# A change to a kernel

A Trainium2 kernel in Tile. Each change is traced through the code before it is run; then its result is given, and at the end why.

## The inputs

From the reference program:

~~~python
D_MODEL = 1024
BATCH = 1
SEQ = 1024
DEPTH = 1
MLA_HEADS = 8
Q_LORA = 256
KV_LORA = 128
QK_NOPE = 64
QK_ROPE = 32
V_HEAD = 64
QK_HEAD = QK_NOPE + QK_ROPE
ROPE_THETA = 10000.0
Q_BLOCK = 128
M_HEADS = 4
M_HEAD = 128
M_WIDTH = M_HEADS * M_HEAD
CONV_K = 5
CHUNK = 128
FFN_DIM = 2816
EPS = 1e-6
IN_SPLITS = (Q_LORA, KV_LORA, QK_ROPE, M_WIDTH, M_WIDTH, 4 * M_HEADS, D_MODEL, D_MODEL)
IN_DIM = Q_LORA + KV_LORA + QK_ROPE + 2 * M_WIDTH + 4 * M_HEADS + 2 * D_MODEL
kernel_name = "hybrid_mla_mlstm_macaron_block"
~~~

The reference program's inputs, by name, type and shape:

~~~text
x: float32 [1, 1024, 1024]
positions: int32 [1, 1024]
ffn1_norm_w: float32 [1, 1024]
ffn1_w_gate: float32 [1, 1024, 2816]
ffn1_w_up: float32 [1, 1024, 2816]
ffn1_w_down: float32 [1, 2816, 1024]
mix_norm_w: float32 [1, 1024]
w_in: float32 [1, 1024, 3504]
q_a_norm_w: float32 [1, 256]
w_uq: float32 [1, 256, 768]
kv_a_norm_w: float32 [1, 128]
w_uk: float32 [1, 128, 512]
w_uv: float32 [1, 128, 512]
q_norm_w: float32 [1, 96]
k_norm_w: float32 [1, 96]
w_branch_a: float32 [1, 512, 1024]
conv_w: float32 [1, 5, 512]
conv_b: float32 [1, 512]
w_mq: float32 [1, 4, 128, 128]
w_mk: float32 [1, 4, 128, 128]
w_mv: float32 [1, 4, 128, 128]
b_igate: float32 [1, 8]
b_fgate: float32 [1, 8]
m_norm_w: float32 [1, 512]
m_skip: float32 [1, 512]
w_branch_b: float32 [1, 512, 1024]
w_out: float32 [1, 1024, 1024]
ffn2_norm_w: float32 [1, 1024]
ffn2_w_gate: float32 [1, 1024, 2816]
ffn2_w_up: float32 [1, 1024, 2816]
ffn2_w_down: float32 [1, 2816, 1024]
final_norm_w: float32 [1, 1024]
~~~

## The kernel

This version passes the check below. Parts that the changes do not touch are left out, as marked.

~~~python
import math
from functools import partial
from itertools import chain
from contextlib import ExitStack
import concourse.bass as bass
import concourse.tile as tile
from concourse import mybir
from concourse.masks import make_identity
from concourse._compat import with_exitstack
F32 = mybir.dt.float32
F32R = mybir.dt.float32r
I32 = mybir.dt.int32
# ... lines 13 to 15 left out
PSUM = bass.MemoryType.PSUM
DRAM = bass.MemoryType.DRAM
P = 128
S = 1024
D = 1024
NT = S // P
KT = D // P
FF = 2816
NF = FF // P
EPS = 1e-6
H = 8
DH = 96
MH = 4
NSM = 432
# ... lines 30 to 41 left out
def f32(ap):
    return ap.bitcast(F32)
@with_exitstack
def block_kernel(ctx, tc, a, out):
    nc = tc.nc
    const = ctx.enter_context(tc.tile_pool(name="const", bufs=1))
    rawp = ctx.enter_context(tc.tile_pool(name="raw", bufs=2))
    nscr = ctx.enter_context(tc.tile_pool(name="nscr", bufs=2))
    small = ctx.enter_context(tc.tile_pool(name="small", bufs=3))
    spool = partial(tc.tile_pool, reuse_waits="tile")
    dram = ctx.enter_context(tc.tile_pool(name="dram", bufs=1, space=DRAM))
# ... lines 53 to 61 left out
    x_d = dram.tile([S, D], F32, name="x_d")
    x2_d = dram.tile([S, D], F32, name="x2_d")
    qk_d = dram.tile([S, 2 * H * DH], F32, name="qk_d")
    v_d = dram.tile([S, 512], F32, name="v_d")
    ga_d = dram.tile([D, S], F32, name="ga_d")
    gb_d = dram.tile([D, S], F32, name="gb_d")
    bm_d = dram.tile([512, S], F32, name="bm_d")
    mw_d = dram.tile([2, 64, P], F32, name="mw_d")
    def mm3(ps, wH, wL, mH, mL, start, stop):
        nc.tensor.matmul(ps, wH, mH, start=start, stop=False)
        nc.tensor.matmul(ps, wH, mL, start=False, stop=False)
        nc.tensor.matmul(ps, wL, mH, start=False, stop=stop)
    def row_bc(dst, src):
        n = src.shape[0]
        nc.sync.dma_start(out=dst, in_=src.rearrange("(o n) -> o n", o=1).broadcast_to([P, n]))
# ... lines 77 to 84 left out
    def raw_tile():
        return rawp.tile([P, D], F32, name="raw", tag="raw")
    def rms_x(t, w_bc, xn, pool=False):
        ss = small.tile([P, 1], F32, name="ss", tag="ss")
        nc.scalar.activation(out=xn, in_=x[t], func=AF.Square, accum_out=ss)
        rs = rstd_of(mean_eps(ss, 1, 1.0 / D), 1)
        if pool:
            nc.gpsimd.tensor_scalar(out=xn, in0=x[t], scalar1=rs, scalar2=1.0, op0=ALU.mult, op1=ALU.mult)
            nc.gpsimd.tensor_tensor(out=xn, in0=xn, in1=w_bc, op=ALU.mult)
        else:
            nc.vector.scalar_tensor_tensor(out=xn, in0=x[t], scalar=rs, in1=w_bc, op0=ALU.mult, op1=ALU.mult)
        return xn
    def big_tiles(names):
        return [big.tile([P, KT, 512], F32R, name=n, tag=f"big{i}") for i, n in enumerate(names)]
    def norm_weight(src):
        w = big.tile([P, D], F32, name="nw", tag="nw")
        row_bc(w, src)
        return w
# ... lines 103 to 109 stand in the diff
            nc.scalar.activation(out=h, in_=ps, func=AF.Copy)
            nc.vector.tensor_tensor(out=XL[t // 4][:, k:k + 4, c], in0=ps, in1=f32(h), op=ALU.subtract)
    def xn_tile(t):
        if t % 4 < 2:
            return nscr.tile([P, D], F32, name="xn", tag="xn")
        return raw_tile()
    def norm_steps(weight, names):
        st = {"xn": {}}
        def norm(t):
            if t == 0:
                st["w"] = norm_weight(weight)
            st["xn"][t] = rms_x(t, st["w"], xn_tile(t), t in (1, 3, 5))
        def turn(t):
            if t == 0:
                st["X"] = big_tiles(names)
            to_features(t, st["xn"].pop(t), st["X"][0::2], st["X"][1::2])
            return st["X"]
        return norm, turn, st
    last_load = [None]
    def split(H_, L_, src, raw):
        last_load[0] = nc.sync.dma_start(out=raw, in_=src).ins
        nc.scalar.activation(out=H_, in_=raw, func=AF.Copy)
        nc.gpsimd.tensor_tensor(out=L_, in0=raw, in1=f32(H_), op=ALU.subtract)
    def load_cols(pool, src, nk, tag):
        raw = raw_tile()[:, :nk * P].rearrange("p (k f) -> p k f", k=nk)
        H_ = pool.tile([P, KT, P], F32R, name=tag + "H", tag=tag + "H")[:, :nk, :]
        L_ = pool.tile([P, KT, P], F32R, name=tag + "L", tag=tag + "L")[:, :nk, :]
        split(H_, L_, src.rearrange("(k p) f -> p k f", p=P), raw)
        return H_, L_
    def load_rows(pool, src, tag):
        raw = raw_tile()
        H_ = pool.tile([P, D], F32R, name=tag + "H", tag=tag + "H")
        L_ = pool.tile([P, D], F32R, name=tag + "L", tag=tag + "L")
        split(H_, L_, src, raw)
        return H_, L_
# ... lines 145 to 169 stand in the diff
            nc.tensor.matmul(ps, w[0][:, k, :], B[0][:, k, :], start=start and k == 0, stop=False, skip_group_check=True)
            nc.tensor.matmul(ps, w[0][:, k, :], B[1][:, k, :], start=False, stop=False, skip_group_check=True)
            nc.tensor.matmul(ps, w[1][:, k, :], B[0][:, k, :], start=False, stop=stop and k == 3, skip_group_check=True)
    def vsum(R, a, b, op, eng=None):
        s = R.sum()
        o = s if len(a.shape) == 2 else quarter(s)
        (eng or nc.vector).tensor_tensor(out=o, in0=a, in1=b, op=op)
        return o
    def into(eng, out, a, b, op):
        eng.tensor_tensor(out=out, in0=a, in1=b, op=op)
        return out
    class Combined:
# ... lines 182 to 350 stand in the diff
                nc.scalar.activation(out=H_, in_=r, func=AF.Copy)
                nc.vector.tensor_tensor(out=L_, in0=r, in1=f32(H_), op=ALU.subtract)
                return H_, L_
            def one(t, j, hl):
                H_, L_ = hl
                ts_ = slice(t * P, (t + 1) * P)
                for i, (l, r) in enumerate(((H_, H_), (H_, L_), (L_, H_))):
                    nc.tensor.matmul(banks[t], l[:, 0, ts_], r[:, 1, :], start=start and j == 0 and i == 0,
                                     stop=stop and j == n - 1 and i == 2, skip_group_check=True)
            for j in range(n - tails):
                hl = load(j)
                for t in range(4):
                    one(t, j, hl)
                yield j
            rest = [(j, load(j)) for j in range(n - tails, n)]
            for t in range(4):
                for j, hl in rest:
                    one(t, j, hl)
                yield n + t
        def run(*args, each=lambda t: None, step=None, **kw):
            for s in products(*args, **kw):
                if s >= n:
                    each(s - n)
                elif step is not None:
                    step(s)
        lo, hi = slice(0, 512), slice(512, 1024)
        def add(out, a, b):
# ... lines 378 to 402 stand in the diff
        def c12(t):
# ... lines 404 to 410 stand in the diff
            done(t + 4)
        run(4, e, True, True, each=c21, step=step, tails=last)
    cs = const.tile([P, 2, NT, 16], F32, name="cs")
    wcn = const.tile([P, 384], F32, name="wcn")
    wqk = const.tile([P, 2, DH], F32, name="wqk")
# ... lines 416 to 418 left out
    def constants():
        R = raw_tile()
        def part(o, shape):
            n = math.prod(shape)
            v = R[:, o:o + n]
            return v.rearrange("p (a b c) -> p a b c", a=shape[0], b=shape[1]) if len(shape) == 3 else \
                v.rearrange("p (a b) -> p a b", a=shape[0]) if len(shape) == 2 else v
        ang, kf, ki = part(0, (NT, 16)), part(128, (NT, 16)), part(256, (NT, 16)).bitcast(I32)
        r, w_ = part(384, (2, NT, 16)), part(640, (2, NT, 16))
        posf, inv, pos = part(896, (NT,)), part(904, (16,)), part(920, (NT,)).bitcast(I32)
        nc.sync.dma_start(out=pos, in_=a["positions"][0].rearrange("(t p) -> p t", p=P))
        nc.vector.tensor_copy(out=posf, in_=pos)
        for i in range(16):
            nc.gpsimd.memset(inv[:, i:i + 1], float(10000.0 ** (-i / 16)))
        nc.vector.tensor_tensor(out=ang, in0=posf.unsqueeze(2).broadcast_to([P, NT, 16]),
                                in1=inv.unsqueeze(1).broadcast_to([P, NT, 16]), op=ALU.mult)
        nc.vector.tensor_scalar(out=kf, in0=ang, scalar1=1.0 / TWO_PI, scalar2=None, op0=ALU.mult)
        nc.vector.tensor_copy(out=ki, in_=kf)
        nc.vector.tensor_copy(out=kf, in_=ki)
        nc.vector.scalar_tensor_tensor(out=r[:, 1], in0=kf, scalar=-PI_1, in1=ang, op0=ALU.mult, op1=ALU.add)
        nc.vector.scalar_tensor_tensor(out=r[:, 1], in0=kf, scalar=-PI_2, in1=r[:, 1], op0=ALU.mult, op1=ALU.add)
        nc.vector.scalar_tensor_tensor(out=r[:, 1], in0=kf, scalar=-PI_3, in1=r[:, 1], op0=ALU.mult, op1=ALU.add)
        nc.vector.tensor_scalar(out=r[:, 0], in0=r[:, 1], scalar1=PI / 2, scalar2=None, op0=ALU.add)
        nc.vector.tensor_scalar(out=w_, in0=r, scalar1=PI, scalar2=-TWO_PI, op0=ALU.is_gt, op1=ALU.mult)
        nc.vector.tensor_tensor(out=r, in0=r, in1=w_, op=ALU.add)
        nc.vector.tensor_scalar(out=w_, in0=r, scalar1=-PI, scalar2=TWO_PI, op0=ALU.is_lt, op1=ALU.mult)
        nc.vector.tensor_tensor(out=r, in0=r, in1=w_, op=ALU.add)
        nc.vector.tensor_scalar(out=r, in0=r, scalar1=PI_SAFE, scalar2=-PI_SAFE, op0=ALU.min, op1=ALU.max)
        nc.scalar.activation(out=cs, in_=r, func=AF.Sin)
        row_bc(wcn[:, 0:256], a["q_a_norm_w"][0])
        row_bc(wcn[:, 256:384], a["kv_a_norm_w"][0])
        row_bc(wqk[:, 0], a["q_norm_w"][0])
        row_bc(wqk[:, 1], a["k_norm_w"][0])
        nc.vector.tensor_scalar(out=wqk[:, 0], in0=wqk[:, 0], scalar1=float(DH ** -0.5), scalar2=None, op0=ALU.mult)
        row_bc(gbias[:, 0], a["b_igate"][0])
        row_bc(gbias[:, 1], a["b_fgate"][0])
        for j in range(5):
            nc.sync.dma_start(out=mcol[:, j, :], in_=a["conv_w"][0, j].rearrange("(h p) -> p h", p=P))
        for j, n in ((5, "conv_b"), (6, "m_norm_w"), (7, "m_skip")):
            nc.sync.dma_start(out=mcol[:, j, :], in_=a[n][0].rearrange("(h p) -> p h", p=P))
    cosT, sinT = cs[:, 0], cs[:, 1]
    w_in = a["w_in"][0]
    wsm, early = [], {}
    mix_norm, mix_turn, mid = norm_steps(a["mix_norm_w"][0], ["HH0", "HL0", "HH1", "HL1"])
    def load_small(pool):
        for k in range(0, KT, 2):
            raw = raw_tile()[:, :2 * NSM].rearrange("p (k f) -> p k f", k=2)
            rows = w_in[k * P:(k + 2) * P, :].rearrange("(k p) f -> p k f", p=P)
            nc.sync.dma_start(out=raw[:, :, 0:O_M], in_=rows[:, :, 0:O_M])
            nc.sync.dma_start(out=raw[:, :, O_M:NSM], in_=rows[:, :, O_G:O_G + 16])
            wH, wL = [pool.tile([P, 2, NSM], F32R, name="ws" + n, tag=f"ws{n}{k}") for n in "HL"]
            nc.scalar.activation(out=wH, in_=raw, func=AF.Copy)
            nc.gpsimd.tensor_tensor(out=wL, in0=raw, in1=f32(wH), op=ALU.subtract)
            wsm.append((wH, wL))
    def small_cols(t, ps):
        HH, HL = mid["X"][0::2], mid["X"][1::2]
        hf, c = t // 4, slice((t % 4) * P, (t % 4 + 1) * P)
        for k in range(KT):
            mm3(ps[:, :NSM], HH[hf][:, k, c], HL[hf][:, k, c], wsm[k // 2][0][:, k % 2, :], wsm[k // 2][1][:, k % 2, :], k == 0, k == KT - 1)
        return ps
    smallp = ctx.enter_context(ExitStack())
    with ExitStack() as st:
        R = Rolling(st)
# ... lines 482 to 491 stand in the diff
            for t in range(NT):
                x_ = xp.tile([P, D], F32, name="x", tag="x")
                nc.sync.dma_start(out=x_, in_=a["x"][0, t * P:(t + 1) * P, :])
                x.append(x_)
                if t == 0:
# ... lines 497 to 517 stand in the diff
        xhi = xo_st.enter_context(spool(name="xhi", bufs=1))
        x[:] = [(xlo if t < 4 else xhi).tile([P, D], F32, name=f"x{t}") for t in range(NT)]
        def done(t):
            nc.sync.dma_start(out=x_d[t * P:(t + 1) * P, :], in_=x[t])
            mix_norm(t)
# ... lines 523 to 529 stand in the diff
            def step(j):
                if 1 <= j < 5:
                    mix_turn(j - 1)
            return step
        down(R, comb, a["x"][0], 0.5, x, done, between)
        xo_st.close()
    HH, HL = mid["X"][0::2], mid["X"][1::2]
    psum = ctx.enter_context(ExitStack())
    psA = psum.enter_context(spool(name="psA", bufs=4, space=PSUM))
    psB = psum.enter_context(spool(name="psB", bufs=2, space=PSUM))
    loaded = {}
    def in_cols(wcol, o, evac, between=None):
        wH, wL = loaded.pop(o) if o in loaded else load_cols(wcol, w_in[:, o:o + P], KT, "d")
        for hf in range(2):
            if hf and between is not None:
                between()
            ps = psA.tile([P, 512], F32, name="pin", tag="a")
# ... lines 547 to 549 left out
    def gate_cols(wcol, gst, o, dst, f, between=None):
        def evac(hf, ps):
            g = gst.tile([P, 512], F32, name="gst", tag="s")
            nc.scalar.activation(out=g, in_=ps, func=AF.Copy)
            nc.scalar.dma_start(out=dst[f * P:(f + 1) * P, hf * 512:(hf + 1) * 512], in_=g)
        in_cols(wcol, o + f * P, evac, between)
    def gate_halves(wcol, gst, o, dst, f):
        wH, wL = load_cols(wcol, w_in[:, o + f * P:o + (f + 1) * P], KT, "d")
        for hf in range(2):
            ps = psA.tile([P, 512], F32, name="pin", tag="a")
# ... lines 560 to 562 left out
            nc.scalar.activation(out=g, in_=ps, func=AF.Copy)
            nc.scalar.dma_start(out=dst[f * P:(f + 1) * P, hf * 512:(hf + 1) * 512], in_=g)
            yield
    with ExitStack() as st:
        wcol = st.enter_context(spool(name="wcol", bufs=2, side="right"))
        gst = st.enter_context(spool(name="gst", bufs=2, side="right"))
        upp = st.enter_context(spool(name="upp", bufs=3))
        ft = st.enter_context(spool(name="ft", bufs=2))
        ft1 = st.enter_context(spool(name="ft1", bufs=1))
        uq, ukv = [], []
        def load_up():
# ... lines 574 to 577 left out
            ukv.extend(upp.tile([P, 2, 512], F32R, name="ukv" + n, tag="h" + n) for n in "HL")
            raw = raw_tile().rearrange("p (i f) -> p i f", i=2)
# ... lines 580 to 627 left out
        def norm_rope(t, qk):
# ... lines 629 to 638 left out
            for i in range(2):
                rt = ft1.tile([P, 2, 8, 2, 16], F32, name="rt", tag="rt")
                tc_, ts_ = rt[:, 0], rt[:, 1]
                hs = slice(i * 8, (i + 1) * 8)
                for b in range(2):
                    src = qk[:, hs, 64 + 16 * b:80 + 16 * b]
# ... lines 645 to 665 left out
    right = ctx.enter_context(ExitStack())
    wcol = right.enter_context(spool(name="wcol2", bufs=2, side="right"))
    gst = right.enter_context(spool(name="gst2", bufs=2, side="right"))
    with ExitStack() as st:
# ... lines 670 to 674 left out
        G = 64
# ... lines 676 to 714 left out
        def gate_math():
# ... lines 716 to 718 left out
            gi, lf, t1, b_, A_, z = (gtile(n) for n in ("gi", "lf", "t1", "b_", "A_", "z"))
# ... lines 720 to 733 left out
            last = gp.tile([G, 2], F32, name="last")
# ... lines 735 to 748 left out
            rows = gp.tile([1, 3, G], F32, name="rows")
# ... lines 750 to 779 left out
        def cell(h, filler, decay, gT, xc, ot, va, qT, kT):
# ... lines 781 to 811 left out
            C = [None, None]
# ... lines 813 to 826 left out
                        Cn = mc.tile([P, P + 1], F32, name="C", tag=f"C{d}")
# ... lines 828 to 834 left out
            eng = ENG(h)
# ... lines 836 to 865 left out
        ENG = lambda h: nc.vector
        G_B = (0, 1, 2, 4, 8)
        steps = gate_math()
# ... lines 869 to 882 left out
    with ExitStack() as st:
        psA = psT = st.enter_context(spool(name="psT", bufs=4, space=PSUM))
# ... lines 885 to 903 left out
        def prep(h, i, parts=(0, 4)):
            src = tok[h - h % 2, i]
# ... lines 906 to 930 left out
        def turn(pe, PH, PL, j):
# ... lines 932 to 957 left out
        for s in range(N + LEAD + 1):
            if s < N:
# ... lines 960 to 963 left out
                if s == 3:
                    aH, aL, bH, bL = [v.rearrange("p k t -> p (k t)").rearrange("p (j t) -> p j t", j=4)
                                      for v in big_tiles(["aH", "aL", "bH", "bL"])]
                    right.close()
# ... lines 968 to 976 left out
            if 0 <= u < N:
                if u % 2 == 0:
                    P2 = [php.tile([P, NT, 256], F32R, name=n, tag=n) for n in ("PH", "PL")]
                turn(pes.pop(u), P2[0], P2[1], u % 2)
            if todo is not None:
# ... lines 982 to 985 left out
    with ExitStack() as st:
        R = Rolling(st)
        merged = Combined("mo", KT // 2)
        def branch_cols(src, j):
            r = R.raw(4)
            nc.sync.dma_start(out=r, in_=src[:, j * 256:(j + 1) * 256].rearrange("(k p) f -> p k f", p=P))
            return [split_quarter(R, r[:, :, i * P:(i + 1) * P]) for i in range(2)]
        for j in range(KT // 2):
            Wb, Wa = (branch_cols(a[n][0], j) for n in ("w_branch_b", "w_branch_a"))
            merged.put_right(R, j, a["w_out"][0])
            C = []
            for i in range(2):
                fs = slice((2 * j + i) * P, (2 * j + i + 1) * P)
                sg = []
                for src in (gb_d, ga_d):
                    g = nscr.tile([P, S], F32, name="sg", tag="xn")
                    nc.sync.dma_start(out=g, in_=src[fs, :])
                    nc.scalar.activation(out=g, in_=g, func=AF.Sigmoid)
                    sg.append(g)
                for hf in range(2):
                    hs = slice(hf * 512, (hf + 1) * 512)
                    for w, mH, mL, g in ((Wb[i], bH, bL, sg[0]), (Wa[i], aH, aL, sg[1])):
                        p_ = R.bank()
# ... lines 1009 to 1015 stand in the diff
        X2, kept = {}, {}
        xn = {}
        st2 = {}
        xo_st, xr_st, tS = ExitStack(), ExitStack(), ExitStack()
        xlo = xr_st.enter_context(spool(name="xlo2", bufs=1, side="right"))
        xhi = xo_st.enter_context(spool(name="xhi2", bufs=1))
        x[:] = [(xlo if t < 4 else xhi).tile([P, D], F32, name=f"x{t}") for t in range(NT)]
        def done_out(t):
            nc.sync.dma_start(out=x2_d[t * P:(t + 1) * P, :], in_=x[t])
            if t == 0:
                st2["w"] = norm_weight(a["ffn2_norm_w"][0])
# ... lines 1027 to 1051 stand in the diff
        x[:] = [(xlo if t < 4 else xhi).tile([P, D], F32, name=f"x{t}") for t in range(NT)]
        def finish(t):
            if t == 0:
                st2["f"] = norm_weight(a["final_norm_w"][0])
            nc.sync.dma_start(out=out[0, t * P:(t + 1) * P, :], in_=rms_x(t, st2["f"], xn_tile(t)))
        down(R, comb, x2_d, 0.5, x, finish)
# ... lines 1058 to 1061 left out
def kernel(**inputs):
# ... lines 1063 to 1066 left out
    arrays, args = {}, {}
    for name in _INS:
        v = np.ascontiguousarray(inputs[name])
        arrays[f"in_{name}"] = v
        args[name] = nc.dram_tensor(f"in_{name}", v.shape, mybir.dt.from_np(v.dtype), kind="ExternalInput").ap()
    out = nc.dram_tensor("out_0", (1, S, D), F32, kind="ExternalOutput").ap()
    with tile.TileContext(nc, schedule_with_timeline_sim=True) as tc:
        block_kernel(tc, args, out)
    r = run_bass_kernel_spmd(nc, [arrays], core_ids=[0])
    return r.results[0]["out_0"]
~~~

## The check

Each version is built for the chip and then run in the instruction-level simulator with its race detector on. The run must end, and the outputs must be finite and agree with the reference within bounds. A version can fail by a data race, a semaphore race, a deadlock, NaN or inf, wrong values, a read of memory that it has not written, or a refusal by the build. The simulator fills memory that was never written with NaN and refuses most reads of bytes that still belong to an earlier tile. Tile gives a tile its slot at its first write; tiles of one tag take their slots in the order in which the code first writes them, while other ready work may be reordered; a deadlock over slots is found when the kernel is built.

## Change 1, to the kernel above

~~~diff
--- before.py
+++ after.py
@@ -103,7 +103,7 @@
     def to_features(t, xn, XH, XL):
         c = slice((t % 4) * P, (t % 4 + 1) * P)
         for k in range(0, KT, 4):
-            ps = psA.tile([P, 4, P], F32, name="psT", tag="b")
+            ps = psA.tile([P, 4, P], F32, name="psT", tag="b1")
             for i in range(4):
                 nc.tensor.transpose(ps[:, i, :], xn[:, (k + i) * P:(k + i + 1) * P], ident)
             h = XH[t // 4][:, k:k + 4, c]
@@ -145,25 +145,53 @@
     QS = [P, 4, P]
     class Rolling:
         def __init__(self, st):
-            self.rw = st.enter_context(spool(name="rw", bufs=3))
+            self.rw = st.enter_context(spool(name="rw", bufs=4))
             self.wt = st.enter_context(spool(name="wt", bufs=6))
-            self.tp = st.enter_context(spool(name="tp", bufs=16))
-            self.ps = st.enter_context(spool(name="ps8", bufs=8, space=PSUM))
+            self.tp = st.enter_context(spool(name="tp", bufs=8))
+            self.hp = st.enter_context(spool(name="hp", bufs=6))
+            self.ps = st.enter_context(spool(name="ps8", bufs=4, space=PSUM))
+            self.turn = self.next = 0
         def raw(self, n):
             return self.rw.tile([P, n, 1024 // n], F32, name="rw", tag="rw")
+        def ring(self, n):
+            slots = ((self.rw, "rw"),) * 4 + ((rawp, "raw"),) * 2 + ((nscr, "xn"),) * 2
+            pool, tag = slots[self.turn % 8]
+            self.turn += 1
+            return pool.tile([P, n, 1024 // n], F32, name="rw", tag=tag)
         def pair(self):
             return self.wt.tile([P, 2, 512], F32R, name="w", tag="w")
         def sum(self):
             return self.tp.tile([P, 512], F32, name="s", tag="s")
-        def bank(self):
-            return self.ps.tile([P, 512], F32, name="pb", tag="b")
+        def long(self):
+            return self.hp.tile([P, 512], F32, name="h", tag="h")
+        def bank(self, group=None):
+            if group is None:
+                group = self.next = 1 - self.next
+            return self.ps.tile([P, 512], F32, name="pb", tag=f"b{group}")
+    last_of = {}
+    def in_order(fn, *args):
+        traced = nc.cur_bb.bb.instructions
+        last = traced[-1]
+        got = fn(*args)
+        traced = nc.cur_bb.bb.instructions
+        k = len(traced)
+        new = []
+        while k and traced[k - 1] is not last and traced[k - 1].name != last.name:
+            k -= 1
+            new.append(traced[k])
+        for ins in reversed(new):
+            e = str(ins.engine)
+            if e in last_of:
+                tc.add_manual_dep(ins, last_of[e], mybir.DependencyInfo(mybir.DependencyClass.NoSync, mybir.DependencyReason.DATA), reason="in_order")
+            last_of[e] = ins.name
+        return got
     def quarter(v):
         return v.rearrange("p (k f) -> p k f", k=4)
     def split_quarter(R, src):
         w = R.pair()
         H_, L_ = quarter(w[:, 0, :]), quarter(w[:, 1, :])
         nc.scalar.activation(out=H_, in_=src, func=AF.Copy)
-        nc.gpsimd.tensor_tensor(out=L_, in0=src, in1=f32(H_), op=ALU.subtract)
+        nc.vector.tensor_tensor(out=L_, in0=src, in1=f32(H_), op=ALU.subtract)
         return H_, L_
     def product(ps, w, B, start, stop):
         for k in range(4):
@@ -182,169 +210,249 @@
         def __init__(self, name, n):
             self.left = {m: [dram.tile([P, 512], F32, name=f"{name}h{m}_{j}") for j in range(n)] for m in range(1, 8)}
             self.right = {m: [dram.tile([P, 512], F32, name=f"{name}w{m}_{j}") for j in range(n)] for m in range(4, 8)}
+            self.p1 = {(j, i): dram.tile([P, 512], F32, name=f"{name}p{j}_{i}") for j in range(min(n, 3)) for i in range(2)}
             self.n = n
+        def store(self, m, j, v):
+            nc.sync.dma_start(out=self.left[m][j], in_=v)
+        def sums_left(self, R, j, c11, c12, c21, c22):
+            got = {}
+            def one():
+                got[11] = c11
+                if c11 is None:
+                    got[11] = R.long()
+                    nc.sync.dma_start(out=got[11], in_=self.left[1][j])
+                got[1] = vsum(R, c12, c22, ALU.add)
+                self.store(5, j, got[1])
+            def two():
+                got[2] = vsum(R, got[1], got[11], ALU.subtract)
+                self.store(6, j, got[2])
+            def three():
+                self.store(7, j, into(nc.vector, c12, got[11], c12, ALU.subtract))
+            def four():
+                self.store(3, j, into(nc.vector, got[2], c21, got[2], ALU.subtract))
+            return [one, two, three, four]
         def put_left(self, R, j, c11, c12, c21, c22):
-            def put(m, v):
-                nc.sync.dma_start(out=self.left[m][j], in_=v)
-            if c11 is not None:
-                put(1, c11)
-            else:
-                c11 = R.sum()
-                nc.sync.dma_start(out=c11, in_=self.left[1][j])
-            put(2, c21)
-            put(4, c22)
-            s1 = vsum(R, c12, c22, ALU.add)
-            put(5, s1)
-            s2 = vsum(R, s1, c11, ALU.subtract)
-            put(6, s2)
-            put(7, into(nc.vector, c12, c11, c12, ALU.subtract))
-            put(3, into(nc.vector, s2, c21, s2, ALU.subtract))
+            for m, v in ((1, c11), (2, c21), (4, c22)):
+                self.store(m, j, v)
+            for f in self.sums_left(R, j, c11, c12, c21, c22):
+                f()
+        def sums_right(self, rows, j, ring):
+            self.rows = rows
+            r = []
+            def load():
+                for i in range(2):
+                    r.append(ring(2))
+                    nc.sync.dma_start(out=r[i], in_=rows[(2 * j + i) * P:(2 * j + i + 1) * P, :].rearrange("p (h d) -> p h d", h=2))
+            def one():
+                into(nc.vector, r[0][:, 0, :], r[0][:, 1, :], r[0][:, 0, :], ALU.subtract)
+            def two():
+                into(nc.vector, r[0][:, 1, :], r[1][:, 1, :], r[0][:, 1, :], ALU.subtract)
+                nc.sync.dma_start(out=self.right[5][j], in_=r[0][:, 0, :])
+                nc.sync.dma_start(out=self.right[7][j], in_=r[0][:, 1, :])
+            def three():
+                into(nc.vector, r[1][:, 1, :], r[1][:, 1, :], r[0][:, 0, :], ALU.subtract)
+            def four():
+                into(nc.vector, r[1][:, 0, :], r[1][:, 0, :], r[1][:, 1, :], ALU.subtract)
+                nc.sync.dma_start(out=self.right[6][j], in_=r[1][:, 1, :])
+                nc.sync.dma_start(out=self.right[4][j], in_=r[1][:, 0, :])
+            return load, [one, two, three, four]
         def put_right(self, R, j, rows):
-            self.rows = rows
-            r = [R.raw(2) for _ in range(2)]
-            for i in range(2):
-                nc.sync.dma_start(out=r[i], in_=rows[(2 * j + i) * P:(2 * j + i + 1) * P, :].rearrange("p (h d) -> p h d", h=2))
-            b11, b12, b21, b22 = (r[i][:, h, :] for i in range(2) for h in range(2))
-            t1 = vsum(R, b12, b11, ALU.subtract)
-            t2 = vsum(R, b22, t1, ALU.subtract)
-            t3 = vsum(R, b22, b12, ALU.subtract)
-            for m, v in ((5, t1), (6, t2), (7, t3)):
-                nc.sync.dma_start(out=self.right[m][j], in_=v)
-            nc.sync.dma_start(out=self.right[4][j], in_=vsum(R, b21, t2, ALU.subtract))
+            load, steps = self.sums_right(rows, j, R.raw)
+            load()
+            for f in steps:
+                f()
         def right_quarter(self, m, j):
             if m > 3:
                 return self.right[m][j]
             i, h = ((0, 0), (1, 0), (1, 1))[m - 1]
             return self.rows[(2 * j + i) * P:(2 * j + i + 1) * P, h * 512:(h + 1) * 512]
-    def combine_x(R, t, xn, X, T, kept):
+    def combine_x(R, t, xn, X, kept):
         i = t % 4
         c = slice(i * P, (i + 1) * P)
         ps = []
         for k in range(0, KT, 4):
-            p_ = R.bank().rearrange("p (k t) -> p k t", k=4)
+            p_ = R.bank(1).rearrange("p (k t) -> p k t", k=4)
             for n in range(4):
                 nc.tensor.transpose(p_[:, n, :], xn[:, (k + n) * P:(k + n + 1) * P], ident)
             ps.append(p_)
-        def put(dst, src, eng):
+        def put(dst, src):
             nc.scalar.activation(out=dst[0][:, :, c], in_=src, func=AF.Copy)
-            eng.tensor_tensor(out=dst[1][:, :, c], in0=src, in1=f32(dst[0][:, :, c]), op=ALU.subtract)
+            nc.vector.tensor_tensor(out=dst[1][:, :, c], in0=src, in1=f32(dst[0][:, :, c]), op=ALU.subtract)
         if t < 4:
-            put(X["B11"], ps[0], nc.vector)
-            kept[i] = R.sum()
-            nc.scalar.activation(out=quarter(kept[i]), in_=ps[0], func=AF.Copy)
-            put(X["B21"], ps[1], nc.vector)
+            kept[i] = [quarter(R.sum()) for _ in range(2)]
+            for n, v, s in zip(("B11", "B21"), ps, kept[i]):
+                put(X[n], v)
+                nc.scalar.activation(out=s, in_=v, func=AF.Copy)
             return
-        b11 = quarter(kept.pop(i))
-        b22 = quarter(R.sum())
+        b11, b21 = kept.pop(i)
+        b22, t2 = quarter(R.long()), quarter(R.long())
         nc.scalar.activation(out=b22, in_=ps[1], func=AF.Copy)
         t1 = into(nc.vector, b11, ps[0], b11, ALU.subtract)
-        t2 = vsum(R, ps[1], t1, ALU.subtract)
-        t3 = quarter(R.sum())
-        into(nc.vector, t3, b22, ps[0], ALU.subtract)
-        t4 = quarter(R.sum())
-        into(nc.gpsimd, t4, f32(X["B21"][0][:, :, c]), t2, ALU.subtract)
-        into(nc.gpsimd, t4, t4, f32(X["B21"][1][:, :, c]), ALU.add)
-        put(T("T2"), t2, nc.vector)
-        put(T("T1"), t1, nc.gpsimd)
-        put(T("T3"), t3, nc.vector)
-        put(X["B22"], b22, nc.gpsimd)
-        put(T("T4"), t4, nc.gpsimd)
+        into(nc.vector, t2, ps[1], t1, ALU.subtract)
+        put(X["B22"], ps[1])
+        t3 = into(nc.vector, b22, b22, ps[0], ALU.subtract)
+        t4 = into(nc.vector, b21, b21, t2, ALU.subtract)
+        for n, v in (("T1", t1), ("T2", t2), ("T3", t3), ("T4", t4)):
+            put(X[n], v)
     def x_quarters(names):
         big0, big1, big2, big3 = big_tiles(names)
         X = {"B11": (big0[:, 0:4, :], big1[:, 0:4, :]), "B21": (big0[:, 4:8, :], big1[:, 4:8, :]),
              "B22": (big2[:, 4:8, :], big3[:, 4:8, :]), "T1": (big2[:, 0:4, :], big3[:, 0:4, :])}
-        def T(n):
-            return X[n]
-        return X, T
+        return X
     def t_tiles(X, pool, n):
         X[n] = tuple(pool.tile([P, 4, 512], F32R, name=n + s, tag=n + s) for s in "HL")
-    def gate_up(R, X, wg, wu, wd, comb, early, hooks={}):
+    AHEAD = 4
+    def gate_up(R, X, wg, wu, wd, comb, hooks={}):
         saved = {}
-        def first(j, whole):
-            raws, w, bank, p1 = [], [], [], []
+        n = comb.n
+        def load(src, j):
+            ra, rb = R.ring(4), R.ring(4)
+            for kh, r in enumerate((ra, rb)):
+                nc.sync.dma_start(out=r, in_=src[kh * 512:(kh + 1) * 512, j * 256:(j + 1) * 256].rearrange("(k p) f -> p k f", p=P))
+            return ra[:, :, 0:P], rb[:, :, 0:P], ra[:, :, P:256], rb[:, :, P:256]
+        def copy(src):
+            v = R.sum()
+            nc.scalar.activation(out=v, in_=src, func=AF.Copy)
+            return v
+        def silu(v, src):
+            nc.scalar.activation(out=v, in_=src, func=AF.Silu)
+            return v
+        def begin(j):
+            raws, banks, saved[j] = [], [], []
             for src in (wg, wu):
-                if whole:
-                    ra, rb = R.raw(4), R.raw(4)
-                    for kh, r in enumerate((ra, rb)):
-                        nc.sync.dma_start(out=r, in_=src[kh * 512:(kh + 1) * 512, j * 256:(j + 1) * 256].rearrange("(k p) f -> p k f", p=P))
-                    raws.append((ra[:, :, 0:P], rb[:, :, 0:P], ra[:, :, P:256], rb[:, :, P:256]))
+                r = R.raw(8)
+                nc.sync.dma_start(out=r, in_=src[:, j * 256:j * 256 + P].rearrange("(k p) f -> p k f", p=P))
+                raws.append(r)
+            for r in raws:
+                a = R.bank()
+                product(a, split_quarter(R, r[:, 0:4, :]), X["B11"], True, True)
+                p1 = R.long()
+                nc.scalar.activation(out=p1, in_=a, func=AF.Copy)
+                nc.sync.dma_start(out=comb.p1[j, len(saved[j])], in_=p1)
+                saved[j].append(comb.p1[j, len(saved[j])])
+                banks.append(a)
+            for a, r in zip(banks, raws):
+                product(a, split_quarter(R, r[:, 4:8, :]), X["B21"], False, True)
+            g = silu(R.long(), banks[0])
+            nc.sync.dma_start(out=comb.left[1][j], in_=into(nc.vector, g, banks[1], g, ALU.mult))
+        raws, tails = {}, {}
+        def products_of(j, i, h):
+            v = {}
+            def act(key, val, psum=None):
+                if i == 0:
+                    h[key] = silu(R.long(), psum if psum is not None else val)
                 else:
-                    r = R.raw(8)
-                    nc.sync.dma_start(out=r, in_=src[:, j * 256:j * 256 + P].rearrange("(k p) f -> p k f", p=P))
-                    raws.append((r[:, 0:4, :], r[:, 4:8, :]))
-            return raws
-        def p1_of(raw):
-            a = R.bank()
-            product(a, split_quarter(R, raw[0]), X["B11"], True, True)
-            p1 = R.sum()
-            nc.scalar.activation(out=p1, in_=a, func=AF.Copy)
-            return a, p1
-        def p2_of(a, raw):
-            product(a, split_quarter(R, raw[1]), X["B21"], False, True)
-        def silu(v, src=None):
-            nc.scalar.activation(out=v, in_=v if src is None else src, func=AF.Silu)
-            return v
-        def others(raw, p1, between=None):
-            a11, a12, a21, a22 = raw
-            s1 = vsum(R, a21, a22, ALU.add)
-            s2 = vsum(R, s1, a11, ALU.subtract)
-            b = R.bank()
-            product(b, split_quarter(R, s2), X["T2"], True, True)
-            u2 = into(nc.vector, p1, b, p1, ALU.add)
-            if between is not None:
-                between()
-            c = R.bank()
-            product(c, split_quarter(R, s1), X["T1"], True, True)
-            p5 = R.sum()
-            nc.scalar.activation(out=p5, in_=c, func=AF.Copy)
-            s3 = vsum(R, a11, a21, ALU.subtract)
-            d = R.bank()
-            product(d, split_quarter(R, s3), X["T3"], True, True)
-            u3 = vsum(R, d, u2, ALU.add)
-            c22 = into(nc.gpsimd, p5, u3, p5, ALU.add)
-            s4 = into(nc.vector, s2, a12, s2, ALU.subtract)
-            product(c, split_quarter(R, s4), X["B22"], False, True)
-            c12 = into(nc.vector, u2, c, u2, ALU.add)
-            e = R.bank()
-            product(e, split_quarter(R, a22), X["T4"], True, True)
-            c21 = into(nc.vector, u3, e, u3, ALU.add)
-            return c12, c21, c22
-        def begin(j):
-            raws = first(j, False)
-            got = [p1_of(r) for r in raws]
-            for (a, _), r in zip(got, raws):
-                p2_of(a, r)
-            g = silu(R.sum(), got[0][0])
-            h11 = into(nc.vector, g, got[1][0], g, ALU.mult)
-            nc.sync.dma_start(out=comb.left[1][j], in_=h11)
-            saved[j] = [p for _, p in got]
-        def pair(j):
-            if j in hooks:
-                hooks[j]()
-            raws = first(j, True)
-            h11 = None
-            outs = []
-            for i, raw in enumerate(raws):
-                if j in saved:
-                    outs.append(others(raw, saved[j][i]))
-                else:
-                    a, p1 = p1_of(raw)
-                    outs.append(others(raw, p1, lambda: p2_of(a, raw)))
-                    if i == 0:
-                        h11 = silu(R.sum(), a)
-                    else:
-                        into(nc.vector, h11, a, h11, ALU.mult)
-                if i == 0:
-                    g = [silu(v) for v in outs[0]]
-            comb.put_right(R, j, wd)
-            c12, c21, c22 = (into(nc.gpsimd, g_, u_, g_, ALU.mult) for g_, u_ in zip(g, outs[1]))
-            comb.put_left(R, j, h11, c12, c21, c22)
-        return begin, pair
+                    into(nc.vector, h[key], psum if psum is not None else val, h[key], ALU.mult)
+                    if key in (1, 2, 4):
+                        comb.store(key, j, h[key])
+            def prep1():
+                v["w"] = {1: split_quarter(R, raws[j, i][0])}
+            def prep6():
+                a11, a12, a21, a22 = raws[j, i]
+                v["s1"] = vsum(R, a21, a22, ALU.add)
+                v["s2"] = vsum(R, v["s1"], a11, ALU.subtract)
+                v["w"] = {**v.get("w", {}), 6: split_quarter(R, v["s2"])}
+            def prep2():
+                v["w"][2] = split_quarter(R, raws[j, i][1])
+            def prep5():
+                v["w"][5] = split_quarter(R, v["s1"])
+            def prep7():
+                v["s3"] = vsum(R, raws[j, i][0], raws[j, i][2], ALU.subtract)
+                v["w"][7] = split_quarter(R, v["s3"])
+            def prep3():
+                s4 = into(nc.vector, v["s2"], raws[j, i][1], v["s2"], ALU.subtract)
+                v["w"][3] = split_quarter(R, s4)
+            def prep4():
+                v["w"][4] = split_quarter(R, raws[j, i][3])
+                if i == 0 and j + 1 < n:
+                    raws[j + 1, 1] = load(wu, j + 1)
+                elif i == 1 and j + 1 < n:
+                    ld, tails[j + 1] = comb.sums_right(wd, j + 1, R.ring)
+                    ld()
+                    if j + 2 < n:
+                        raws[j + 2, 0] = load(wg, j + 2)
+            def mm(m, bank, B, start=True):
+                def f():
+                    if start:
+                        v[bank] = R.bank()
+                    if m == 6 and j in saved:
+                        v["p1"] = R.sum()
+                        nc.sync.dma_start(out=v["p1"], in_=saved[j][i])
+                    product(v[bank], v["w"].pop(m), X[B], start, True)
+                return f
+            def post1():
+                v["p1"] = copy(v["a"])
+            def post6():
+                v["u2"] = into(nc.vector, v["p1"], v["b"], v["p1"], ALU.add)
+            def post2():
+                act(1, None, v["a"])
+            def post5():
+                v["p5"] = copy(v["c"])
+            def post7():
+                v["u3"] = vsum(R, v["d"], v["u2"], ALU.add)
+                act(4, into(nc.vector, v["p5"], v["u3"], v["p5"], ALU.add))
+            def post3():
+                act("12", into(nc.vector, v["u2"], v["c"], v["u2"], ALU.add))
+            def post4():
+                act(2, into(nc.vector, v["u3"], v["e"], v["u3"], ALU.add))
+            got = [(prep6, mm(6, "b", "T2"), post6), (prep5, mm(5, "c", "T1"), post5), (prep7, mm(7, "d", "T3"), post7),
+                   (prep3, mm(3, "c", "B22", False), post3), (prep4, mm(4, "e", "T4"), post4)]
+            if j not in saved:
+                got.insert(0, (prep1, mm(1, "a", "B11"), post1))
+                got.insert(2, (prep2, mm(2, "a", "B21", False), post2))
+            return got
+        def pairs():
+            items = []
+            for j in range(n):
+                h = {}
+                for i in range(2):
+                    got = products_of(j, i, h)
+                    items += [(j if k == i == 0 else None, *g, (j, h) if k == len(got) - 1 and i == 1 else None) for k, g in enumerate(got)]
+            rest = []
+            def prologue():
+                raws[0, 0] = load(wg, 0)
+                raws[0, 1] = load(wu, 0)
+                ld, tails[0] = comb.sums_right(wd, 0, R.ring)
+                ld()
+                if n > 1:
+                    raws[1, 0] = load(wg, 1)
+                for it in items[:AHEAD]:
+                    it[1]()
+            in_order(prologue)
+            def after(k):
+                _, _, _, post, end = items[k]
+                post()
+                if end is not None:
+                    j, h = end
+                    rest.extend(comb.sums_left(R, j, h.get(1), h["12"], h[2], h[4]))
+            def step(k):
+                j, _, mm, _, _ = items[k]
+                if j is not None:
+                    rest.extend(tails.pop(j))
+                mm()
+                if k + AHEAD < len(items):
+                    items[k + AHEAD][1]()
+                if k:
+                    after(k - 1)
+                for f in rest[:1]:
+                    f()
+                del rest[:1]
+            for k in range(len(items)):
+                j = items[k][0]
+                if j in hooks:
+                    hooks[j]()
+                in_order(step, k)
+            def end():
+                after(len(items) - 1)
+                for f in rest:
+                    f()
+            in_order(end)
+        return begin, pairs
     def down(R, comb, resid, scale, xo, done, between=lambda: None, last=3):
         n = comb.n
         def products(m, banks, start, stop, tails=1):
             def load(j):
-                r = R.raw(2)
+                r = R.ring(2)
                 nc.sync.dma_start(out=r[:, 0, :], in_=comb.left[m][j])
                 nc.sync.dma_start(out=r[:, 1, :], in_=comb.right_quarter(m, j))
                 H_, L_ = R.pair(), R.pair()
@@ -378,25 +486,25 @@
             nc.vector.scalar_tensor_tensor(out=out, in0=a, scalar=scale, in1=b, op0=ALU.mult, op1=ALU.add)
         for t in range(NT):
             nc.sync.dma_start(out=xo[t], in_=resid[t * P:(t + 1) * P, :])
-        a = [R.bank() for _ in range(4)]
+        a = [R.bank(0) for _ in range(4)]
         run(1, a, True, True)
         u2 = [R.sum() for _ in range(4)]
         for t in range(4):
             nc.scalar.activation(out=u2[t], in_=a[t], func=AF.Copy)
-        b = [R.bank() for _ in range(4)]
+        b = [R.bank(1) for _ in range(4)]
         run(6, b, True, True, each=lambda t: into(nc.vector, u2[t], b[t], u2[t], ALU.add))
         run(2, a, False, True, each=lambda t: add(xo[t][:, lo], a[t], xo[t][:, lo]))
-        c = [R.bank() for _ in range(4)]
+        c = [R.bank(1) for _ in range(4)]
         run(5, c, True, True)
         p5 = [R.sum() for _ in range(4)]
         for t in range(4):
             nc.scalar.activation(out=p5[t], in_=c[t], func=AF.Copy)
-        d = [R.bank() for _ in range(4)]
+        d = [R.bank(0) for _ in range(4)]
         def c22(t):
-            u3 = vsum(R, d[t], u2[t], ALU.add)
+            u3 = into(nc.vector, R.long(), d[t], u2[t], ALU.add)
             add(xo[t][:, hi], u2[t], xo[t][:, hi])
             x = xo[t + 4]
-            into(nc.gpsimd, p5[t], u3, p5[t], ALU.add)
+            into(nc.vector, p5[t], u3, p5[t], ALU.add)
             add(x[:, lo], u3, x[:, lo])
             add(x[:, hi], p5[t], x[:, hi])
         run(7, d, True, True, each=c22)
@@ -404,7 +512,7 @@
             add(xo[t][:, hi], c[t], xo[t][:, hi])
             done(t)
         run(3, c, False, True, each=c12, tails=last)
-        e = [R.bank() for _ in range(4)]
+        e = [R.bank(0) for _ in range(4)]
         step = between()
         def c21(t):
             add(xo[t + 4][:, lo], e[t], xo[t + 4][:, lo])
@@ -482,10 +590,12 @@
         psA = R.ps
         fw1 = a["ffn1_w_gate"][0], a["ffn1_w_up"][0], a["ffn1_w_down"][0]
         comb = Combined("f1", NF // 2)
-        X, T = x_quarters(["XH0", "XL0", "XH1", "XL1"])
+        X = x_quarters(["XH0", "XL0", "XH1", "XL1"])
         kept = {}
-        begin, pair = gate_up(R, X, *fw1, comb, None, {2: constants})
+        begin, pairs = gate_up(R, X, *fw1, comb)
         tS = ExitStack()
+        for n in ("T4", "T3"):
+            t_tiles(X, tS.enter_context(spool(name="t" + n, bufs=1, side="right")), n)
         with ExitStack() as st2:
             xp = st2.enter_context(spool(name="xp", bufs=4))
             xn = {}
@@ -497,21 +607,19 @@
                     w1 = norm_weight(a["ffn1_norm_w"][0])
                 if t < 4:
                     xn[t] = rms_x(t, w1, xn_tile(t))
-                    combine_x(R, t, xn.pop(t), X, T, kept)
+                    combine_x(R, t, xn.pop(t), X, kept)
                 if t == 3:
                     begin(0)
             for t in range(4, NT):
                 xn[t] = rms_x(t, w1, xn_tile(t))
-        tA = tS.enter_context(spool(name="tA", bufs=1, side="right"))
-        tB = tS.enter_context(spool(name="tB", bufs=1, side="right"))
         tC = tS.enter_context(spool(name="tC", bufs=1))
-        for p_, n in ((tA, "T2"), (tB, "T3"), (tC, "T4")):
-            t_tiles(X, p_, n)
+        t_tiles(X, tC, "T2")
         for t in range(4, NT):
-            combine_x(R, t, xn.pop(t), X, T, kept)
+            combine_x(R, t, xn.pop(t), X, kept)
         begin(1)
-        for j in range(NF // 2):
-            pair(j)
+        begin(2)
+        constants()
+        pairs()
         tS.close()
         xo_st, xr_st = ExitStack(), ExitStack()
         xlo = xr_st.enter_context(spool(name="xlo", bufs=1, side="right"))
@@ -523,7 +631,7 @@
             if t >= 4:
                 mix_turn(t)
                 if t == NT - 2:
-                    early[0] = small_cols(0, R.bank())
+                    early[0] = small_cols(0, R.bank(1))
         def between():
             xr_st.close()
             load_small(smallp.enter_context(spool(name="ws", bufs=1, side="right")))
@@ -1009,7 +1117,7 @@
                         for k in range(4):
                             mm3(p_, w[0][:, k, :], w[1][:, k, :], mH[:, k, hs], mL[:, k, hs], k == 0, k == 3)
                         nc.vector.tensor_tensor(out=g[:, hs], in0=p_, in1=g[:, hs], op=ALU.mult)
-                    C.append(vsum(R, sg[0][:, hs], sg[1][:, hs], ALU.add, nc.gpsimd))
+                    C.append(vsum(R, sg[0][:, hs], sg[1][:, hs], ALU.add))
             merged.put_left(R, j, *C)
         comb = Combined("f2", NF // 2)
         fw2 = a["ffn2_w_gate"][0], a["ffn2_w_up"][0], a["ffn2_w_down"][0]
@@ -1027,25 +1135,23 @@
             xn[t] = rms_x(t, st2["w"], xn_tile(t), t in (1, 3, 5))
         def between_out():
             xr_st.close()
-            X, T = x_quarters(["YH0", "YL0", "YH1", "YL1"])
+            X = x_quarters(["YH0", "YL0", "YH1", "YL1"])
             X2.update(X)
-            tA = tS.enter_context(spool(name="tA2", bufs=1, side="right"))
-            tB = tS.enter_context(spool(name="tB2", bufs=1, side="right"))
-            t_tiles(X2, tA, "T2")
-            t_tiles(X2, tB, "T3")
+            for n in ("T4", "T3"):
+                t_tiles(X2, tS.enter_context(spool(name="u" + n, bufs=1, side="right")), n)
             for t in range(4):
-                combine_x(R, t, xn.pop(t), X2, lambda n: X2[n], kept)
+                combine_x(R, t, xn.pop(t), X2, kept)
         down(R, merged, x_d, 1.0, x, done_out, between_out, last=2)
         xo_st.close()
         tC = tS.enter_context(spool(name="tC2", bufs=1))
-        t_tiles(X2, tC, "T4")
-        begin, pair = gate_up(R, X2, *fw2, comb, None)
+        t_tiles(X2, tC, "T2")
+        begin, pairs = gate_up(R, X2, *fw2, comb)
         begin(0)
         for t in range(4, NT):
-            combine_x(R, t, xn.pop(t), X2, lambda n: X2[n], kept)
+            combine_x(R, t, xn.pop(t), X2, kept)
         begin(1)
-        for j in range(NF // 2):
-            pair(j)
+        begin(2)
+        pairs()
         tS.close()
         xlo = st.enter_context(spool(name="xlo3", bufs=1, side="right"))
         xhi = st.enter_context(spool(name="xhi3", bufs=1))
~~~

### Trace

1. Hunks in order.
 - `to_features`: PSUM tag becomes `b1`.
 - `Rolling`: `rw` 3→4, `tp` 16→8, new `hp` of 6 (`long`), `ps8` 8 banks of one tag → tags `b0`/`b1` with 4 each, and `ring` over `rw`×4, `raw`×2, `xn`×2.
 - `in_order` is new. `split_quarter` moves its subtract to VectorE.
 - `Combined`: DRAM `p1`, `sums_left`, in-place `sums_right`.
 - `combine_x`: `kept` holds two sums, and the T arithmetic is in place.
 - `gate_up`: `pairs` pipelines with `AHEAD = 4`.
 - `down`: ring loads, explicit bank groups, `u3` in `long`.
 - Callers: T4/T3 are allocated before `xp`, T2 later; `begin(2)`; `constants()` moved; branch sum on VectorE.

2. Space. Old Rolling: 3·4096 + 16·2048 = 45056 B beside `wt`. New: 4·4096 + 8·2048 + 6·2048 = 45056 B. T4+T3 (32 KiB) beside `xp` (16 KiB) equal the 48 KiB of three T pairs that stood there later. PSUM: 2 tags × 4 = 8 banks. No growth.

3. `sums_right` in place, with r0=(b11,b12) and r1=(b21,b22). `one`: r0[0]=b12−b11=t1. `two`: r0[1]=b22−b12=t3, stored to 7, and t1 to 5. `three`: r1[1]=b22−t1=t2. `four`: r1[0]=b21−t2, stored to 4, and t2 to 6. No value is overwritten before its last reader. `sums_left` keeps the old algebra; stores 1, 2 and 4 come from `act` or `put_left`, and for saved j store 1 comes from `begin`.

4. `combine_x`. b11 becomes ps0−b11=t1; t2=ps1−t1; `put(X["B22"], ps[1])` precedes the overwrite of b22 by t3=b22−ps0; t4=b21−t2. Each VectorE instruction has at most one PSUM input, so the one-PSUM-input limit in the Trainium skill's PSUM page holds. No GpSimd operand lies in PSUM.

5. Do the 8 `kept` sums leave room for `begin(0)`? Four t's take 2 sums each, filling all 8 slots. `begin` draws only `R.raw`, `R.pair`, `R.bank` and `R.long`, no `sum`. In `between_out` the earlier `u2` and `p5` (8 sums) had their last reads in `run(7)`, already traced. No blockage.

6. Saved p1: `comb.p1[j, len(saved[j])]` is evaluated at length 0, then 1, both in the DMA and in the append, so keys (j,0),(j,1) exist for j<3. `begin(2)` runs before `pairs`. Item `mm(6)` loads it before `post6` reads it.

7. Item order. For j≥3, insert(0) then insert(2) give 1,6,2,5,7,3,4. Bank "c" is started by m=5 and read by `post5`, then m=3 adds with start=False; "a" likewise. Between them no other group starts in that bank, since each holds its own tile. At most three banks are live in all.

8. Raw loads. The ring pairs are g0,u0,r0,g1,u1,r1,g2,u2,... and each has its slots once the pairs four or more earlier are free. u1 at `prep4` of (0,0) needs g0, whose last split is just above. r1 at (0,1) needs u0, likewise. g2 at k=5 needs r0, whose four tails ran at k=0..3. g3 at k=15 needs u1, whose last split is just above, and r1: `tails` enter at k=10 ahead of the left sums and finish at k=13. For 14-item and longer j's the margin grows. The last j is guarded by `j + 1 < n` and `j + 2 < n`. `raws[j+1,0]` exists from the previous j's `prep4`.

9. Sum slots within `in_order`, 7-item halves, next base B. At B+4: u2, s1', s2', p5, got1 = 5. At B+5: u2, s1', s2', p5, u3, got1, got2 = 7, within 8. The 5-item halves overlap less.

10. Long slots. Saved j: at B+3 h4, h12, h2, h4' = 4; B+4 adds h12' and got11 = 6; `one` is the last reader of h4, so h2' at B+5 makes 6 again. For j≥3: B+3 has 5; at B+6 h1, h12, h2, h1', h4', h12' = 6; `three` then ends h1; B+7 has at most 6. This is exactly full, never over. Since `one` precedes the next allocation in trace order, the engine chains agree with the slot order.

11. Weight pairs: at step k, pairs k+1..k+4 are live and k is being released, within 6. `v["w"]` exists before each `prep` that indexes it.

12. Is `in_order` itself a cycle? It links each new instruction to the previous one of its engine with NoSync, and steps 8 to 10 show that trace order is feasible. The first argument is the later instruction, which matches the documented parameters only if "from" is the dependent one; no printed line settles this direction. A reversed meaning would give cycles. Residual risk.

13. `down`, first block: does a ring load collide with live `xn` tiles? Ring turns before `run(4)`: 66 in `pairs` plus 6·11 = 132, and 132 mod 8 = 4, so loads 0 and 1 take tag `raw`, and 2 and 3 take `xn`. At that point xn[2], xn[3] hold `raw`, and `load_small`'s four raw tiles come first. They wait for `mix_turn(2)` and `mix_turn(3)`, traced at steps 3 and 4, after load(0). Is that a deadlock? These turns need only bank group 1 (c was read in `run(3)`), the big tiles and `ident`; nothing from load(0), the w pairs or e (group 0). No `in_order` chain covers `down`, so ready turns may overtake. The unchanged `load_small` waits on the same turns. Loads 8, 9 (`raw`) and 10 (`xn`) precede xn[4..7], which come only in `done(t+4)` after all loads. No cycle.

14. Second block: `run(3)` loads are all traced before `done_out(0)`; `between_out` consumes xn[0..3] before `run(4)` loads. The pair ring starts at turn 28 mod 8 = 4, and the four-pairs-back argument is unchanged. `begin(0)` uses only `rw` while xn[4..7] hold the others.

15. Bank groups in `down`: a(0), b(1), c(1) after b is read, d(0) after a is read in `run(2)`, e(0) after d. `mix_turn`, `combine_x` and `small_cols` use group 1, free after `run(3)`. `early[0]` outlives its pool; its reading lines are left out.

16. `constants()` writes `cs`, `wcn`, `gbias` before their later readers, and xn[6], xn[7] are already consumed when it takes `raw`.

17. Weighing. No certain fault was found. The riskiest access is load(0) of `run(4)` in a `raw` slot held by xn[2] or xn[3]; `mix_turn(j - 1)`, independent of those loads, closes it. The exactly full `long` tag is closed by `one` preceding h2'. A deadlock remains the main alternative. The forecast is a pass.

Verdict before the run: it passes the check (chance of passing: 75 in 100).

### Result

The version passed the check. It also gave the right result on a Trainium2 chip.

## Why change 1 passed

A near version was refused by the build:

~~~text
ValueError: Not enough space for pool "tC" with 16 kb per partition, max_allocated=0 in MemoryType.SB. There was 13.5 kb per partition left
  Pool allocated at kernel.py:609
  line 1177, in kernel: block_kernel(tc, args, out)
~~~

From that version to this one (the hunks that bear on the fault; 8 others are left out):

~~~diff
--- before.py
+++ after.py
@@ -148,7 +148,8 @@
             self.rw = st.enter_context(spool(name="rw", bufs=4))
             self.wt = st.enter_context(spool(name="wt", bufs=6))
-            self.tp = st.enter_context(spool(name="tp", bufs=16))
-            self.ps = st.enter_context(spool(name="ps8", bufs=8, space=PSUM))
-            self.turn = 0
+            self.tp = st.enter_context(spool(name="tp", bufs=8))
+            self.hp = st.enter_context(spool(name="hp", bufs=6))
+            self.ps = st.enter_context(spool(name="ps8", bufs=4, space=PSUM))
+            self.turn = self.next = 0
         def raw(self, n):
             return self.rw.tile([P, n, 1024 // n], F32, name="rw", tag="rw")
@@ -162,6 +163,10 @@
         def sum(self):
             return self.tp.tile([P, 512], F32, name="s", tag="s")
-        def bank(self):
-            return self.ps.tile([P, 512], F32, name="pb", tag="b")
+        def long(self):
+            return self.hp.tile([P, 512], F32, name="h", tag="h")
+        def bank(self, group=None):
+            if group is None:
+                group = self.next = 1 - self.next
+            return self.ps.tile([P, 512], F32, name="pb", tag=f"b{group}")
     last_of = {}
     def in_order(fn, *args):
@@ -206,4 +211,5 @@
             self.left = {m: [dram.tile([P, 512], F32, name=f"{name}h{m}_{j}") for j in range(n)] for m in range(1, 8)}
             self.right = {m: [dram.tile([P, 512], F32, name=f"{name}w{m}_{j}") for j in range(n)] for m in range(4, 8)}
+            self.p1 = {(j, i): dram.tile([P, 512], F32, name=f"{name}p{j}_{i}") for j in range(min(n, 3)) for i in range(2)}
             self.n = n
         def store(self, m, j, v):
@@ -214,5 +220,5 @@
                 got[11] = c11
                 if c11 is None:
-                    got[11] = R.sum()
+                    got[11] = R.long()
                     nc.sync.dma_start(out=got[11], in_=self.left[1][j])
                 got[1] = vsum(R, c12, c22, ALU.add)
@@ -325,18 +327,19 @@
                 a = R.bank()
                 product(a, split_quarter(R, r[:, 0:4, :]), X["B11"], True, True)
-                saved[j].append(copy(a))
+                p1 = R.long()
+                nc.scalar.activation(out=p1, in_=a, func=AF.Copy)
+                nc.sync.dma_start(out=comb.p1[j, len(saved[j])], in_=p1)
+                saved[j].append(comb.p1[j, len(saved[j])])
                 banks.append(a)
             for a, r in zip(banks, raws):
                 product(a, split_quarter(R, r[:, 4:8, :]), X["B21"], False, True)
-            g = silu(R.sum(), banks[0])
+            g = silu(R.long(), banks[0])
             nc.sync.dma_start(out=comb.left[1][j], in_=into(nc.vector, g, banks[1], g, ALU.mult))
         raws, tails = {}, {}
         def products_of(j, i, h):
             v = {}
-            if j in saved:
-                v["p1"] = saved[j][i]
             def act(key, val, psum=None):
                 if i == 0:
-                    h[key] = silu(R.sum() if psum is not None else val, psum if psum is not None else val)
+                    h[key] = silu(R.long(), psum if psum is not None else val)
                 else:
                     into(nc.vector, h[key], psum if psum is not None else val, h[key], ALU.mult)
@@ -373,4 +376,7 @@
                     if start:
                         v[bank] = R.bank()
+                    if m == 6 and j in saved:
+                        v["p1"] = R.sum()
+                        nc.sync.dma_start(out=v["p1"], in_=saved[j][i])
                     product(v[bank], v["w"].pop(m), X[B], start, True)
                 return f
@@ -585,8 +591,10 @@
         fw1 = a["ffn1_w_gate"][0], a["ffn1_w_up"][0], a["ffn1_w_down"][0]
         comb = Combined("f1", NF // 2)
-        X, T = x_quarters(["XH0", "XL0", "XH1", "XL1"])
+        X = x_quarters(["XH0", "XL0", "XH1", "XL1"])
         kept = {}
         begin, pairs = gate_up(R, X, *fw1, comb)
         tS = ExitStack()
+        for n in ("T4", "T3"):
+            t_tiles(X, tS.enter_context(spool(name="t" + n, bufs=1, side="right")), n)
         with ExitStack() as st2:
             xp = st2.enter_context(spool(name="xp", bufs=4))
@@ -600,16 +608,13 @@
                 if t < 4:
                     xn[t] = rms_x(t, w1, xn_tile(t))
-                    combine_x(R, t, xn.pop(t), X, T, kept)
+                    combine_x(R, t, xn.pop(t), X, kept)
                 if t == 3:
                     begin(0)
             for t in range(4, NT):
                 xn[t] = rms_x(t, w1, xn_tile(t))
-        tA = tS.enter_context(spool(name="tA", bufs=1, side="right"))
-        tB = tS.enter_context(spool(name="tB", bufs=1, side="right"))
         tC = tS.enter_context(spool(name="tC", bufs=1))
-        for p_, n in ((tA, "T2"), (tB, "T3"), (tC, "T4")):
-            t_tiles(X, p_, n)
+        t_tiles(X, tC, "T2")
         for t in range(4, NT):
-            combine_x(R, t, xn.pop(t), X, T, kept)
+            combine_x(R, t, xn.pop(t), X, kept)
         begin(1)
         begin(2)
~~~

The change could most easily have broken on SBUF space. The near version held `rw` at 4 slots and `tp` at `bufs=16`: 4·4096 + 16·2048 = 49152 B per partition. The build then refused `tC`: 16 kb wanted, 13.5 kb left, so 2.5 kb short.

This version has `self.tp = st.enter_context(spool(name="tp", bufs=8))` and `hp` with `bufs=6`: 16384 + 16384 + 12288 = 45056 B, the same as the passing kernel's 3·4096 + 16·2048. The 4096 B freed turn 13.5 kb into 17.5 kb, enough for `tC` with 1.5 kb over.

Moving T4 and T3 ahead of `xp` adds no peak. A T pair is 2·4·512·4 = 16384 B, so T4, T3 and the four 4096 B `xp` slots come to 48 KiB, and so do the three T pairs after `xp` closes.

Fourteen slots can replace sixteen because `begin` parks p1 in DRAM (`comb.p1`) and reloads it at `mm(6)`, while the `silu` results kept in `h` use `long`. At its fullest `long` holds exactly 6, and `one` ends the earlier h4 before the next h2 is written.

The deciding rule, that pools open together must fit in a partition, comes from the message; the sizes come from the code.

The trace in hindsight. The forecast was right. Step 2 decided it: 45056 B before and after, and 48 KiB of T and `xp` space on both sides, both recounted. Steps 9 and 10 supplied the other half, at most 7 of 8 sums inside `pairs` and 6 of 6 longs. The 6 holds on recount. The 7 is an upper bound, since `p5` has its last read in `act(4, ...)` before `got[2]` is written, which leaves 6 live at once. The `sum` tag is exactly full elsewhere, with the 8 `kept` tiles of step 5. 

Step 12 left the direction of `add_manual_dep` as a guess; the build and the run settle that it makes no cycle. Step 15 rested on left-out lines for the reader of `early[0]`; the pass in the check and on the chip shows no fault there. Step 13's doubt about load(0) waiting on a `raw` slot is settled too: the build found no cycle. Step 17 ranked that wait as riskiest and did not name the space margin.

To carry over. When a change adds slots to one pool and splits another, add up in bytes all pools open together at the tightest later allocation, then count the peak live tiles of each shrunken tag in trace order.
